# A change to a kernel

A Trainium2 kernel in raw Bass. Each change is traced through the code before it is run; then its result is given, and at the end why.

## The inputs

From the reference program:

~~~python
D_MODEL = 1024
BATCH = 1
SEQ = 256
DEPTH = 2
MIX_WIDTH = D_MODEL
N_MIX_GROUPS = 4
GROUP_WIDTH = MIX_WIDTH // N_MIX_GROUPS
HEAD_DIM = 64
N_HEADS_G = GROUP_WIDTH // HEAD_DIM
NORM_EPS = 1e-6
NEG_INF = -1e30
ROPE_THETA = 500000.0
ROPE_DIMS = HEAD_DIM // 4
RET_THETA = 10000.0
RET_CHUNK = 128
MOBA_BLOCK = 256
MOBA_TOPK = 3
SSM_D_INNER = GROUP_WIDTH
SSM_HEADDIM = 64
SSM_HEADS = SSM_D_INNER // SSM_HEADDIM
SSM_NGROUPS = 2
SSM_D_STATE = 128
SSM_CONV = 4
SSM_CHUNK = 256
SSM_CONV_CH = SSM_D_INNER + 2 * SSM_NGROUPS * SSM_D_STATE
NSA_CMP_BLOCK = 32
NSA_CMP_STRIDE = 16
NSA_CMP_HIDDEN = 256
NSA_SLC_BLOCK = 64
NSA_SLC_TOPK = 16
NSA_WINDOW = 512
NSA_FORCE_BONUS = 1e6
PEER_HEADS = 8
PEER_NKEYS = 128
PEER_EXPERTS = PEER_NKEYS * PEER_NKEYS
PEER_KEY_DIM = 128
PEER_TOPK = 16
PEER_TOKEN_BLOCK = 128
Q_BLOCK = 128
SEQ_MULTIPLE = 256
IN_COLS = sum(w for _, w in IN_SPLITS)
kernel_name = 'hybrid_ret_moba_ssd_nsa_peer'
_drawn_inputs = setup_inputs
def setup_inputs(seed: int = 0) -> dict:
    key = jax.random.key(seed)
    k = jax.random.split(key, 23)
    f32 = jnp.float32
    L = DEPTH
    def normal(kk, shape, scale):
        return scale * jax.random.normal(kk, shape, f32)
    def gain(kk, shape):
        return 1.0 + 0.05 * jax.random.normal(kk, shape, f32)
    flat_cmp = NSA_CMP_BLOCK * HEAD_DIM
    dt0 = jnp.exp(jax.random.uniform(k[7], (L, SSM_HEADS), f32, math.log(1e-3), math.log(1e-1)))
    return {
        'x': normal(k[0], (BATCH, SEQ, D_MODEL), 1.0),
        'norm_mix': gain(k[1], (L, D_MODEL)),
        'w_in': normal(k[2], (L, D_MODEL, IN_COLS), D_MODEL ** -0.5),
        'ret_norm': gain(k[3], (L, GROUP_WIDTH)),
        'ssm_conv_w': normal(k[4], (L, SSM_CONV, SSM_CONV_CH), SSM_CONV ** -0.5),
        'ssm_conv_b': normal(k[5], (L, SSM_CONV_CH), 0.02),
        'ssm_dt_bias': dt0 + jnp.log(-jnp.expm1(-dt0)),
        'ssm_a_log': jnp.log(jax.random.uniform(k[8], (L, SSM_HEADS), f32, 1.0, 16.0)),
        'ssm_d': gain(k[9], (L, SSM_HEADS)),
        'ssm_norm': gain(k[10], (L, SSM_D_INNER)),
        'nsa_pe_k': normal(k[11], (L, NSA_CMP_BLOCK, HEAD_DIM), 0.1),
        'nsa_w1_k': normal(k[12], (L, flat_cmp, NSA_CMP_HIDDEN), flat_cmp ** -0.5),
        'nsa_w2_k': normal(k[13], (L, NSA_CMP_HIDDEN, HEAD_DIM), NSA_CMP_HIDDEN ** -0.5),
        'nsa_pe_v': normal(k[14], (L, NSA_CMP_BLOCK, HEAD_DIM), 0.1),
        'nsa_w1_v': normal(k[15], (L, flat_cmp, NSA_CMP_HIDDEN), flat_cmp ** -0.5),
        'nsa_w2_v': normal(k[16], (L, NSA_CMP_HIDDEN, HEAD_DIM), NSA_CMP_HIDDEN ** -0.5),
        'w_out': normal(k[17], (L, MIX_WIDTH, D_MODEL), MIX_WIDTH ** -0.5),
        'norm_ffn': gain(k[18], (L, D_MODEL)),
        'peer_wq': normal(k[19], (L, D_MODEL, PEER_HEADS * 2 * PEER_KEY_DIM), D_MODEL ** -0.5),
        'peer_keys': normal(k[20], (L, PEER_HEADS, 2, PEER_NKEYS, PEER_KEY_DIM), PEER_KEY_DIM ** -0.5),
        'peer_u': normal(k[21], (L, PEER_EXPERTS, D_MODEL), D_MODEL ** -0.5),
        'peer_v': normal(k[22], (L, PEER_EXPERTS, D_MODEL), PEER_HEADS ** -0.5),
        'norm_final': gain(k[6], (D_MODEL,)),
    }
def setup_inputs(seed=0):
    import zlib
    import numpy as np
    out = dict(_drawn_inputs(seed))
    spreads = {}
    factors = {'nsa_pe_k': 4.192}
    for name, (base, spread) in spreads.items():
        noise = np.random.default_rng([zlib.crc32(name.encode()), seed]).standard_normal(out[name].shape)
        drawn = base * np.exp(spread * noise) if base else spread * noise
        out[name] = jnp.asarray(drawn.astype(out[name].dtype))
    for name, factor in factors.items():
        out[name] = (out[name] * factor).astype(out[name].dtype)
    return out
~~~

## The kernel

This version passes the check below. Parts that the changes do not touch are left out, as marked.

~~~python
from contextlib import ExitStack
import numpy as np
import concourse.bass as bass
from concourse import mybir
F32 = mybir.dt.float32
F32R = mybir.dt.float32r
F16 = mybir.dt.float16
U32 = mybir.dt.uint32
ALU = mybir.AluOpType
ACT = mybir.ActivationFunctionType
AX = mybir.AxisListType
P = 128
DEPTH, SEQ, D = 2, 256, 1024
TT = SEQ // P
DC = D // P
HD, NH = 64, 4
GW = HD * NH
# ... lines 18 to 23 left out
CHUNKS = CMP_LEN * HD // P
# ... lines 25 to 60 left out
GATE, DT, K_WIN, V_WIN, K_CMP, V_CMP, K_SLC, V_SLC = 0, 12, 128, 192, 256, 320, 384, 448
NSA_Q, MOBA_Q, MOBA_K, MOBA_V, RET_Q, RET_K, RET_V, RET_G, SSM_Z = (256 * i for i in range(2, 11))
YW = 11 * 256
CONSTS = {}
_at = 0
for _name, _width in (("ident", 128), ("tri", 384), ("negk", 384), ("negq", 384), ("gamma", 16),
# ... lines 67 to 79 left out
def shape_constants():
# ... lines 81 to 86 left out
    put("ident", np.eye(P))
# ... lines 88 to 94 left out
    put("gamma", np.concatenate([np.exp(rise), np.exp(-rise) * HD ** -0.5], 2))
# ... lines 96 to 101 left out
    cr, sr = rope(HD, 10000.0)
# ... lines 103 to 116 left out
def bc(ap, axis, n):
    u = ap.unsqueeze(axis)
    shape = list(u.shape)
    shape[axis] = n
    return u.broadcast_to(shape)
# ... lines 122 to 125 left out
class Signals:
    def __init__(self, sem):
# ... lines 128 to 148 left out
        self.roped = sem("roped")
        self.da_ready = sem("da_ready")
        self.tr_done = sem("tr_done")
        self.tr_evac = sem("tr_evac")
# ... lines 153 to 179 left out
        self.w_mul = sem("w_mul")
        self.pair_done = sem("pair_done")
        self.vlo_ready = sem("vlo_ready")
def program(nc, x_t, stream, params, consts, w_last, out_t):
    ctx = ExitStack()
    with ctx:
        def sb(name, shape, dt=F32):
            return ctx.enter_context(nc.sbuf_tensor(name, shape, dt))
        x_in = [ctx.enter_context(nc.semaphore(f"x_in{k}")) for k in range(4)]
        cn_in = ctx.enter_context(nc.semaphore("cn_in"))
        stored = ctx.enter_context(nc.semaphore("stored"))
        wf_in = ctx.enter_context(nc.semaphore("wf_in"))
        f_var = ctx.enter_context(nc.semaphore("f_var"))
        f_rs = ctx.enter_context(nc.semaphore("f_rs"))
        f_step = ctx.enter_context(nc.semaphore("f_step"))
        f_out = ctx.enter_context(nc.semaphore("f_out"))
        s_ones = ctx.enter_context(nc.semaphore("s_ones"))
        id_in = ctx.enter_context(nc.semaphore("id_in"))
        p_sq = ctx.enter_context(nc.semaphore("p_sq"))
        dt_abs = ctx.enter_context(nc.semaphore("dt_abs"))
        dt_one = ctx.enter_context(nc.semaphore("dt_one"))
        dt_ln = ctx.enter_context(nc.semaphore("dt_ln"))
        hid_tr = ctx.enter_context(nc.semaphore("hid_tr"))
# ... lines 203 to 209 stand in the diff
        vb_ready = ctx.enter_context(nc.semaphore("vb_ready"))
        acs_done = ctx.enter_context(nc.semaphore("acs_done"))
        cs_ready = ctx.enter_context(nc.semaphore("cs_ready"))
        cs_exp = ctx.enter_context(nc.semaphore("cs_exp"))
        xc_ready = ctx.enter_context(nc.semaphore("xc_ready"))
        seg_exp = ctx.enter_context(nc.semaphore("seg_exp"))
        rt_sub = ctx.enter_context(nc.semaphore("rt_sub"))
        rt_exp = ctx.enter_context(nc.semaphore("rt_exp"))
        rt_tr = ctx.enter_context(nc.semaphore("rt_tr"))
        g_rs = ctx.enter_context(nc.semaphore("g_rs"))
        cs_done = ctx.enter_context(nc.semaphore("cs_done"))
        dve_step = ctx.enter_context(nc.semaphore("dve_step"))
        def signals_of(layer):
            return Signals(lambda name: ctx.enter_context(nc.semaphore(f"{name}_{layer}")))
        signals = [signals_of(layer) for layer in range(DEPTH)]
        X = sb("X", [P, TT, D])
        WF = sb("WF", [P, D])
        ring = sb("ring", [P, SLOTS, PIECE])
        HX = sb("HX", [P, 2, DC, SEQ], F32R)
        HH, HL = HX[:, 0, :, :], HX[:, 1, :, :]
        WH = sb("WH", [P, 2, PIECE], F32R)
        WL = sb("WL", [P, 2, PIECE], F32R)
        G = sb("G", [P, KEYS, SEQ])
# ... lines 233 to 236 left out
        NS = sb("NS", [P, 16])
        ssum = NS[:, 0:4].rearrange("p (t h) -> p t h", t=TT)
        mean, root, rs, nt = (NS[:, i:i + TT] for i in (4, 6, 8, 10))
# ... lines 240 to 245 left out
        PS = ctx.enter_context(nc.psum_tensor("PS", [P, 8, 512], F32))
        def cn(name, lo=0, hi=None):
            a, b = CONSTS[name]
            return CN[:, a + lo:(b if hi is None else a + hi)]
        def pr(name, lo=0, hi=None):
            a, b = PARAMS[name]
            return PR[:, a + lo:(b if hi is None else a + hi)]
        ident = cn("ident")
        Gf = G[:, :, :].rearrange("p e t -> p (e t)")
        used = [0]
        def region(width):
            lo = used[0]
            used[0] += width
            assert used[0] <= KEYS * SEQ
            return Gf[:, lo:lo + width]
        Y = region(TT * YW).rearrange("p (t n) -> p t n", t=TT)
        XC = region(6 * SEQ).rearrange("p (b n) -> p b n", b=6)
        XS = region(TT * GW).rearrange("p (t n) -> p t n", t=TT)
        XDT = region(TT * GW).rearrange("p (t n) -> p t n", t=TT)
        T = region(12 * SEQ).rearrange("p (b n) -> p b n", b=12)
        TQ_NSA, TQ_MOBA, TK_MOBA, TQ_RET, TK_RET, TK_WIN, TK_SLC = 0, 2, 4, 6, 8, 10, 11
        SC4 = [region(NH * 384).rearrange("p (h n) -> p h n", h=NH) for _ in range(2)]
        PT = [region(NH * 384).rearrange("p (h n) -> p h n", h=NH) for _ in range(2)]
        SEG = region(NH * 384).rearrange("p (h n) -> p h n", h=NH)
        GS = region(2 * 384).rearrange("p (g n) -> p g n", g=2)
# ... lines 271 to 277 stand in the diff
        BL = region(2 * CHUNKS * 32).rearrange("p (s j c) -> p s j c", s=2, j=CHUNKS)
        HV = region(2 * 2 * P).rearrange("p (s b h c) -> p s b h c", s=2, b=2, h=NH)
        HID = region(2 * 2 * P).rearrange("p (s n) -> p s n", s=2)
        KC = region(CPAD)
        VB = region(GW).rearrange("p (h n) -> p h n", h=NH)
        CS = region(TT * NH * CPAD).rearrange("p (t h c) -> p t h c", t=TT, h=NH)
        CP = region(TT * P).rearrange("p (t n) -> p t n", t=TT)
        SM = region(256)
        _s = [0]
        def small(n):
            lo = _s[0]
            _s[0] += n
            assert _s[0] <= 256
            return SM[:, lo:lo + n]
        mx = small(8)
        negm = [small(8) for _ in range(3)]
        rsum = [small(8) for _ in range(3)]
        rinv = [small(8) for _ in range(3)]
        cmx, csum, cinv = small(8), small(8), small(8)
        gate = small(24)
# ... lines 298 to 305 stand in the diff
        QT = late(0, 4096).rearrange("p (b n) -> p b n", b=16)
        S = late(4096, 4096).rearrange("p (t b n) -> p t b n", t=TT, b=16)
        CAND = [late(8192 + 2048 * t, 2048).rearrange("p (h n) -> p h n", h=HEADS) for t in range(TT)]
        EQ = late(0, 2048).rearrange("p (h k a) -> p h k a", h=HEADS, k=TOPK)
        EQ2 = late(2048, 2048).rearrange("p (h k a) -> p h k a", h=HEADS, k=TOPK)
        V16 = late(14336, 512).rearrange("p (t b k) -> p t b k", t=TT, b=16)
        I16 = late(14848, 512).rearrange("p (t b k) -> p t b k", t=TT, b=16).bitcast(U32)
        VC = late(15360, 256).rearrange("p (t h k) -> p t h k", t=TT, h=HEADS)
        PC = late(15616, 256).rearrange("p (t h k) -> p t h k", t=TT, h=HEADS).bitcast(U32)
        late_s = late(15872, 512)
        PAB = late_s[:, 0:128].bitcast(U32).rearrange("p (h k) -> p h k", h=HEADS)
        esum = late_s[:, 128:144]
        RT = late(12544, 768).rearrange("p (t k n) -> p t k n", t=TT, k=3)
        iota_ps = PS[:, 3, 0:TOPK]
        v_ps = PS[:, 3, 16:16 + P].rearrange("p (h k) -> p h k", h=HEADS)
        i_ps = PS[:, 3, 256:256 + 2 * P].rearrange("p (h e k) -> p e h k", h=HEADS, e=2)
        O2 = OH[:, :, 0:OW]
        O1 = OH[:, :, OW:OW + 2 * P]
        iota3 = IOB[:, 0:3 * IW].rearrange("p (a b) -> p a b", a=3)
        iota1 = IOB[:, 3 * IW:3 * IW + P]
        w_whole = PS[:, 2:4, 3 * P:4 * P]
        w_part = [PS[:, 2:4, a * P:(a + 1) * P] for a in range(2)]
        GH, GL = HH, HL
        bank = [PS[:, b, :] for b in range(8)]
        def h_part(k, c):
            return bank[H_BANK[k][c // 2]][:, c % 2 * SEQ:(c % 2 + 1) * SEQ]
        with nc.Block() as block:
            @block.sync
            def _(sp):
# ... lines 335 to 337 left out
                sp.dma_start(cn("ident"), consts[:, 0:P]).then_inc(id_in, 16)
# ... lines 339 to 374 left out
            def _(pool):
                for layer in range(DEPTH):
# ... lines 377 to 384 left out
                    for q, n in enumerate(pieces):
# ... lines 386 to 416 left out
            def _(pe):
                for layer in range(DEPTH):
# ... lines 419 to 423 left out
                    def spin(o, n):
                        for _ in range(n):
# ... lines 426 to 437 left out
                    def by_column(u, b, first=0):
                        for k in range(2):
# ... lines 440 to 443 left out
                            for i, c in enumerate(range(DC)):
# ... lines 445 to 485 left out
                    sets = [0]
                    def turn(blocks):
                        k = sets[0]
                        if k >= 2:
                            pe.wait_ge(L.tr_evac, k - 1)
                        for i, b in enumerate(blocks):
                            mm = nc.tensor.transpose(bank[2 + k % 2][:, i * P:(i + 1) * P], b, ident)
                        mm.then_inc(L.tr_done, 1)
                        sets[0] += 1
                    def columns(c):
                        return [Y[:, t, c + i * P:c + (i + 1) * P] for i in range(2) for t in range(TT)]
# ... lines 497 to 505 left out
                        else:
                            nc.tensor.matmul(o[:, 0:256], a[:, 0:P], b[:, 0:SEQ], start=True, stop=True)
                            mm = nc.tensor.matmul(o[:, 256:384], a[:, P:SEQ], b[:, P:SEQ], start=True, stop=True)
                        mm.then_inc(L.sc_done, 1)
                        scored[0] += 1
                    def half(block, h):
                        return T[(h % 2) * HD:(h % 2) * HD + HD, block, :]
                    def values(weights, v, b=6):
                        for h in range(NH):
                            w, vh = weights(h), v(h)
                            nc.tensor.matmul(bank[b][:, h * HD:(h + 1) * HD], w[:, 0:P], vh[0], start=True, stop=True)
                            o = bank[b][:, 256 + h * HD:256 + (h + 1) * HD]
                            nc.tensor.matmul(o, w[:, P:2 * P], vh[0], start=True, stop=False)
                            mm = nc.tensor.matmul(o, w[:, 2 * P:3 * P], vh[1], start=False, stop=True)
                        mm.then_inc(L.pv_done, 1)
                    def y_values(c, step):
                        return lambda h: [Y[:, t, c + h * step:c + h * step + HD] for t in range(TT)]
                    def turn_group(buf, g):
                        for h in range(NH):
                            pe.wait_ge(L.exp_done, 8 * g + 2 * h + 2)
                            turn([buf[:, h, i * P:(i + 1) * P] for i in range(3)])
                    if layer == 0:
                        pe.wait_ge(s_ones, 1)
                        spin(h_part(0, 0)[:, 0:P], 13)
# ... lines 530 to 538 stand in the diff
                    pe.wait_ge(L.roped, 2)
                    turn(columns(NSA_Q))
                    for g in range(2):
                        scores(XC[:, 2 + g, :], XC[:, 4 + g, :], False)
                    def compress(m):
                        i, k = m // 4, m % 4
                        if k == 0:
                            pe.wait_ge(padded, 2 * layer + 1)
                            pe.wait_ge(L.blocks_ready, i + 1)
                        w = piece(slot_of_w1(m)).rearrange("p (j m) -> p j m", j=CHUNKS // 4)
                        for j in range(CHUNKS // 4):
                            mm = nc.tensor.matmul(bank[7][32 * j:32 * j + 32, i * 256:(i + 1) * 256],
                                                  BL[:, i, CHUNKS // 4 * k + j, :], w[:, j, :],
                                                  start=(k == 0), stop=(k == 3), tile_position=(0, 32 * j))
                        mm.then_inc(L.piece_done, 1)
                    def two_scores(key, h):
                        for i in (h, h + 1):
                            scores(half(TQ_NSA + i // 2, i), half(key, i), True)
                    dta_t = dta.rearrange("p (t h) -> p t h", t=TT)
                    tri = cn("tri")
                    def acr(pair):
                        for i in range(2):
                            h = 2 * pair + i
                            nc.tensor.matmul(bank[6][:, i * SEQ:(i + 1) * SEQ], DA[:, 0, h, :], tri[:, 0:SEQ],
# ... lines 563 to 567 left out
                    pe.wait_ge(L.tr_evac, 4)
# ... lines 569 to 598 left out
                    values(lambda h: SEG[:, h, :], lambda h: [XDT[:, t, h * HD:(h + 1) * HD] for t in range(TT)])
                    project(14, (1,))
                    compress(7)
                    pe.wait_ge(L.tr_evac, 8)
# ... lines 603 to 609 left out
                    pe.wait_ge(L.roped, 3)
                    turn(columns(MOBA_Q))
                    turn(columns(MOBA_K))
# ... lines 613 to 617 left out
                    for b in range(2):
                        mm = nc.tensor.matmul(bank[7][:, 96:160], HV[:, 1, b, :, :].rearrange("p h c -> p (h c)"),
                                              pr("w2v", b * HD, (b + 1) * HD), start=(b == 0), stop=(b == 1))
                    mm.then_inc(kcvc_done, 1)
                    pe.wait_ge(L.tr_evac, 14)
# ... lines 623 to 631 left out
                    for h in range(NH):
                        for t in range(TT):
                            at_ = 256 + (2 * t + h // 2) * CPAD
                            mm = nc.tensor.matmul(bank[7 - h % 2][:, at_:at_ + CPAD],
                                                  half(TQ_NSA + h // 2, h)[:, t * P:(t + 1) * P],
                                                  KC[(h % 2) * HD:(h % 2) * HD + HD, :], start=True, stop=True)
# ... lines 638 to 640 left out
                    pe.wait_ge(L.roped, 4)
                    turn(columns(RET_Q))
                    turn(columns(RET_K))
                    project(17, (0,))
                    pe.wait_ge(cs_exp, layer + 1)
                    turn([CS[:, t, :, :].rearrange("p h c -> p (h c)") for t in range(TT)])
                    pe.wait_ge(L.tr_evac, 16)
# ... lines 648 to 650 left out
                    pe.wait_ge(L.tr_evac, 17)
# ... lines 652 to 658 left out
                    values(lambda h: SC4[1][:, h, :], y_values(RET_V, HD), 7)
                    pe.wait_ge(L.tr_evac, 21)
                    pe.wait_ge(L.pv_evac, 4)
                    values(lambda h: PT[0][:, h, :], y_values(MOBA_V, HD))
                    def m_turn(k, ready, n):
# ... lines 664 to 667 left out
                        for i in range(2):
                            for t in range(TT):
                                at = (2 * i + t) * P
                                mm = nc.tensor.transpose(bank[2 + k % 2][:, at:at + P],
                                                         M[:, t, (c + i) * P:(c + i + 1) * P], ident)
# ... lines 673 to 797 left out
                    for k in range(3):
                        for t in range(TT):
                            o = bank[k][:, t * P:(t + 1) * P] if k < 2 else w_whole[:, t, :]
                            mm = nc.tensor.transpose(o, RT[:, t, k, :], ident)
# ... lines 802 to 857 left out
            def _(act):
# ... lines 859 to 865 left out
                for layer in range(DEPTH):
# ... lines 867 to 883 left out
                    def take(n, next_too=True):
# ... lines 885 to 893 left out
                        dst = Y[:, :, c:c + 256]
# ... lines 895 to 903 left out
                    def taken(dst, width=512):
                        k = turned[0]
                        act.wait_ge(L.tr_done, k + 1)
# ... lines 907 to 910 left out
                    def exps(g, buf, heads=range(NH)):
                        act.wait_ge(L.negm_ready, g + 1)
                        for h in heads:
                            for t in range(TT):
                                s = buf[:, h, 0:P] if t == 0 else buf[:, h, P:3 * P]
                                k = t * NH + h
                                nc.scalar.activation(s, s, ACT.Exp, bias=negm[g][:, k:k + 1], scale=HD ** -0.5,
                                                     accum_out=rsum[g][:, k:k + 1]).then_inc(L.exp_done, 1)
                    def probabilities(buf):
                        for h in range(NH):
                            taken(buf[:, h, :], 384).then_inc(L.tr_evac, 1)
# ... lines 922 to 928 left out
                    rough_root(mean, root, L.var_ready, L.rs_ready, 1)
# ... lines 930 to 942 left out
                    act.wait_ge(L.tr_done, 1)
                    for s in range(2):
                        nc.scalar.copy(K2[0:HD, s, :], bank[2][0:HD, s * SEQ:(s + 1) * SEQ])
                        cp = nc.scalar.copy(K2[HD:P, s, 0:SEQ - 1], bank[2][HD:P, s * SEQ + 1:(s + 1) * SEQ])
                    cp.then_inc(L.tr_evac, 1)
                    turned[0] += 1
                    taken(T[:, TK_WIN:TK_WIN + 2, :]).then_inc(L.tr_evac, 1)
# ... lines 950 to 956 left out
                    nc.scalar.activation(gate.rearrange("p (t k) -> p t k", t=TT), Y[:, :, GATE:GATE + 12],
# ... lines 958 to 960 left out
                    taken(XS[:, :, :]).then_inc(L.tr_evac, 1)
                    taken(T[:, TQ_NSA:TQ_NSA + 2, :]).then_inc(L.tr_evac, 1)
# ... lines 963 to 988 left out
                    nc.scalar.activation(HV[:, 1, :, :, 0:NCMP], bc(hid[:, 1], 2, NH), ACT.Gelu).then_inc(L.hid_ready, 1)
                    taken(T[:, TQ_MOBA:TQ_MOBA + 2, :]).then_inc(L.tr_evac, 1)
                    taken(T[:, TK_MOBA:TK_MOBA + 2, :]).then_inc(L.tr_evac, 1)
# ... lines 992 to 995 left out
                    taken(T[:, TQ_RET:TQ_RET + 2, :]).then_inc(L.tr_evac, 1)
                    taken(T[:, TK_RET:TK_RET + 2, :]).then_inc(L.tr_evac, 1)
                    act.wait_ge(cs_ready, layer + 1)
                    nc.scalar.activation(CS[:, :, :, :], CS[:, :, :, :], ACT.Exp, scale=HD ** -0.5).then_inc(cs_exp, 1)
                    upper(2 * PROJ.index(17) + 1)
                    taken(CP[:, :, :], 256).then_inc(L.tr_evac, 1)
# ... lines 1002 to 1017 left out
                    rough_root(rvar, rroot, L.g_var, g_rs, 1)
                    rough_root(gvar, groot[:, 0:4], L.g_var, g_rs, 2)
# ... lines 1020 to 1031 left out
                    rough_root(mean, root, L.var_ready, L.rs_ready, 2)
# ... lines 1033 to 1159 left out
                            for s in range(SLOTS):
                                high_v(r, s)
                                high_g((s + 1) % SLOTS, r * SLOTS + (s + 1))
                    rounds_out(1, HK // SLOTS - 1)
                    act.wait_ge(L.pair_done, HK // 2)
                    rounds_out(HK // SLOTS - 1, TILES // SLOTS - 1)
                    for s in range(SLOTS):
                        high_v0(TILES - SLOTS + s)
                        if s < SLOTS - 1:
                            high_g(s + 1, TILES - SLOTS + s + 1)
                    nc.scalar.activation(NS[:, 12:13], ident[:, 0:1], ACT.Sqrt)
                    for k in range(4):
                        squares(k // 2, k % 2, 4 + k + 1)
                act.wait_ge(f_var, 1)
                nc.scalar.activation(root, mean, ACT.Sqrt).then_inc(f_rs, 1)
            @block.vector
            def _(dve):
                nc.vector.memset(ones[:, :], 1.0).then_inc(s_ones, 1)
                n = [0]
                for layer in range(DEPTH):
                    L = signals[layer]
                    last = signals[layer - 1]
                    def step(ins):
                        n[0] += 1
# ... lines 1184 to 1189 stand in the diff
                        return V.scalar_tensor_tensor(out=r, in0=t, scalar=1.5, in1=r, op0=ALU.add, op1=ALU.mult)
                    def add_x(t, h, b):
                        V.tensor_tensor(X[:, t, h * 512:h * 512 + 512], X[:, t, h * 512:h * 512 + 512], bank[b],
                                        ALU.add).then_inc(L.x_added, 1)
                    def norm(k, weight):
                        if k == 1:
                            dve.wait_ge(L.sq_ready, 4)
                        elif layer > 0:
                            dve.wait_ge(last.sq_ready, 8)
                        else:
                            dve.wait_ge(p_sq, 4)
                            dve.wait_ge(id_in, 16)
                        V.scalar_tensor_tensor(out=mean, in0=ssum[:, :, 0], scalar=EPS, in1=ssum[:, :, 1], op0=ALU.add,
                                               op1=ALU.add).then_inc(L.var_ready, 1)
                        dve.wait_ge(L.var_ready, k + 1)
                        dve.wait_ge(L.rs_ready, k + 1)
                        step(V.reciprocal(rs, root))
                        step(newton(mean, rs, nt))
                        for t in range(TT):
                            V.tensor_scalar(DG[:, t, :], ident, rs[:, t:t + 1], None, ALU.mult).then_inc(L.diag_ready, 1)
                        if k == 0:
                            dve.wait_ge(L.s_par, 16)
                        for c in range(DC):
                            if c % 2 == 0:
# ... lines 1214 to 1231 left out
                    def rope(y, cos, sin, half, heads):
# ... lines 1233 to 1235 left out
                        c = bc(cos.rearrange("p (t d) -> p t d", t=TT), 2, heads)
                        s = bc(sin.rearrange("p (t d) -> p t d", t=TT), 2, heads)
# ... lines 1238 to 1240 left out
                        return V.tensor_tensor(y, a, b, ALU.add)
                    def gated(k, col):
                        dve.wait_ge(L.z_exp, k + 2)
                        V.scalar_tensor_tensor(out=TB[:, 512 * k:512 * k + 512].rearrange("p (t n) -> p t n", t=TT),
                                               in0=bank[(len(PROJ) - 2 + k) % 2].rearrange("p (t n) -> p t n", t=TT),
                                               scalar=1.0, in1=Y[:, :, col:col + GW], op0=ALU.add,
                                               op1=ALU.mult).then_inc(silu_done, 1)
                    def masked(buf, first, hs):
                        for h in hs:
                            dve.wait_ge(L.sc_done, first + h + 1)
                            V.tensor_tensor(buf[:, h, :], bank[4 + h % 2][:, 0:384], cn("negq"), ALU.add).then_inc(L.sc_evac, 1)
                    def maxima(g, buf, first):
# ... lines 1253 to 1255 left out
                        V.tensor_scalar(negm[g], mx, -(HD ** -0.5), None, ALU.mult).then_inc(L.negm_ready, 1)
                    def heads(flat):
                        return flat.rearrange("p (t h d) -> p t h d", t=TT, h=NH)
                    def columns(f8):
                        return bc(f8.rearrange("p (t h) -> p t h", t=TT), 3, HD)
                    def m_part(c):
                        return M[:, :, c:c + GW].rearrange("p t (h d) -> p t h d", h=NH)
                    def nsa_factor(g, kind):
                        dve.wait_ge(L.exp_done, 8 * g + 8)
                        step(V.reciprocal(rinv[g], rsum[g]))
# ... lines 1266 to 1273 left out
                        nc.vector.tensor_copy(iota3[:, :, 0:IC], cn("iota").rearrange("p (a b) -> p a b", a=3))
                        step(nc.vector.tensor_copy(iota1, cn("iota", 0, P)))
                    conv = pr("conv_w", 0, 30)
                    step(V.tensor_scalar(conv, conv, 0.5, None, ALU.mult))
                    w = pr("conv_w").rearrange("p (b j) -> p b j", b=6)
                    for u in range(N_XBC):
                        dve.wait_ge(L.piece_done, 2 * u + 2)
                        src = bank[u % 2].rearrange("p (k n) -> p k n", k=2)
                        for k in range(2):
                            b = 2 * u + k
                            ins = V.tensor_scalar(XC[:, b, :], src[:, k, :], w[:, b, CONV - 1:CONV],
                                                  pr("conv_b", b, b + 1), ALU.mult, ALU.add)
                        step(ins)
                        for late in range(1, CONV):
                            for k in range(2):
                                b = 2 * u + k
                                ins = V.scalar_tensor_tensor(out=XC[:, b, late:SEQ], in0=src[:, k, 0:SEQ - late],
                                                             scalar=w[:, b, CONV - 1 - late:CONV - late],
                                                             in1=XC[:, b, late:SEQ], op0=ALU.mult, op1=ALU.add)
                            if late < CONV - 1:
                                step(ins)
                            else:
                                ins.then_inc(L.conv_ready, 1)
# ... lines 1297 to 1306 stand in the diff
                    V.tensor_tensor(dte, dtx, dtz, ALU.min).then_inc(dt_abs, 1)
                    dve.wait_ge(L.tr_evac, 1)
                    for s, pe_name in enumerate(("pe_k", "pe_v")):
                        k2 = K2[:, s, :].rearrange("p (c j e) -> p e j c", e=2, j=CMP_STRIDE // 2)
                        for hi in range(2):
                            src = k2[:, 0, :, hi:hi + NCMP]
                            ins = V.tensor_tensor(BL[:, s, 8 * hi:8 * hi + 8, 0:NCMP], src,
                                                  bc(pr(pe_name, 8 * hi, 8 * hi + 8), 2, NCMP), ALU.add)
                            if hi == 1:
                                ins.then_inc(L.blocks_ready, 1)
                    for u in range(N_XBC):
                        dve.wait_ge(conv_tanh, N_XBC * layer + u + 1)
                        ins = V.scalar_tensor_tensor(out=XC[:, 2 * u:2 * u + 2, :],
                                                     in0=bank[4 + u].rearrange("p (k n) -> p k n", k=2), scalar=1.0,
                                                     in1=XC[:, 2 * u:2 * u + 2, :], op0=ALU.add, op1=ALU.mult)
                    ins.then_inc(xc_ready, 1)
                    dve.wait_ge(L.evac, 3)
                    rope(Y[:, :, NSA_Q:NSA_Q + GW].rearrange("p t (b n) -> p t b n", n=HD)[:, :, :, 0:ROPE16],
                         cn("c16"), cn("s16"), ROPE16 // 2, NH).then_inc(L.roped, 1)
                    dve.wait_ge(dt_exp, 2 * layer + 1)
                    V.tensor_scalar(dtu, dte, 1.0, None, ALU.add).then_inc(dt_one, 1)
                    dve.wait_ge(dt_one, layer + 1)
                    step(V.tensor_scalar(dtd, dtu, -1.0, None, ALU.add))
                    step(V.tensor_scalar(dtz, dtd, 0.0, None, ALU.is_equal))
                    step(V.tensor_tensor(dtd, dtd, dtz, ALU.add))
                    step(V.reciprocal(dtd, dtd))
# ... lines 1333 to 1336 left out
                    step(V.tensor_tensor(dtl, dtl, dtz, ALU.add))
# ... lines 1338 to 1340 left out
                    step(V.tensor_tensor(dtx, dtx, dtl, ALU.add))
                    dve.wait_ge(dt_exp, 2 * layer + 2)
                    step(V.tensor_scalar(avec, avec, -1.0, None, ALU.mult))
                    V.tensor_tensor(dta.rearrange("p (t h) -> p t h", t=TT), x8, bc(avec, 1, TT), ALU.mult).then_inc(L.da_ready, 1)
                    dve.wait_ge(L.da_ready, 1)
                    V.tensor_copy(DA[:, :, :, :], bc(dta.rearrange("p (t h) -> p t h", t=TT), 3, P)).then_inc(L.da_ready, 1)
                    def decays(pair):
                        dve.wait_ge(L.acr_done, pair + 1)
                        for i in range(2):
                            h = 2 * pair + i
                            V.scalar_tensor_tensor(out=SEG[:, h, 0:256], in0=bank[6][:, i * SEQ:(i + 1) * SEQ],
                                                   scalar=acs[:, h:h + 1], in1=cn("negk", 0, 256),
                                                   op0=ALU.subtract, op1=ALU.add)
                            V.scalar_tensor_tensor(out=SEG[:, h, 256:384], in0=bank[6][:, i * SEQ + P:(i + 1) * SEQ],
                                                   scalar=acs[:, 4 + h:5 + h], in1=cn("negk", 256, 384),
                                                   op0=ALU.subtract, op1=ALU.add).then_inc(L.seg_ready, 1)
                    def rope_ret(k):
                        y = Y[:, :, RET_Q + k * GW:RET_Q + k * GW + GW].rearrange("p t (b n) -> p t b n", n=HD)
                        step(rope(y, cn("cr"), cn("sr"), HD // 2, NH))
                        g = cn("gamma").rearrange("p (t b) -> p t b", t=TT)[:, :, k * NH:k * NH + NH]
                        return V.tensor_tensor(y, y, bc(g, 3, HD), ALU.mult)
# ... lines 1362 to 1369 left out
                    step(V.tensor_scalar(gate, gate, 1.0, None, ALU.add))
                    step(V.reciprocal(gate, gate))
# ... lines 1372 to 1377 left out
                    dve.wait_ge(L.tr_evac, 3)
# ... lines 1379 to 1381 left out
                    rope(Y[:, :, MOBA_Q:MOBA_Q + 2 * GW].rearrange("p t (b n) -> p t b n", n=HD)[:, :, :, 0:ROPE16],
                         cn("c16"), cn("s16"), ROPE16 // 2, 2 * NH).then_inc(L.roped, 1)
                    dve.wait_ge(seg_exp, layer + 1)
                    V.tensor_tensor(SEG[:, :, :].rearrange("p (g h) n -> p g h n", g=2),
                                    SEG[:, :, :].rearrange("p (g h) n -> p g h n", g=2), bc(GS[:, :, :], 2, 2),
                                    ALU.mult).then_inc(L.ps_ready, 1)
                    step(V.tensor_tensor(heads(yb), heads(XS[:, :, :].rearrange("p t n -> p (t n)")),
                                         bc(bc(pr("ssm_d"), 2, HD), 1, TT), ALU.mult))
                    dve.wait_ge(L.roped, 3)
# ... lines 1391 to 1393 left out
                    V.tensor_tensor(ya, bank[6].rearrange("p (t n) -> p t n", t=TT), yb.rearrange("p (t n) -> p t n", t=TT),
                                    ALU.add).then_inc(L.pv_evac, 1)
                    dve.wait_ge(L.evac, 8)
                    rope_ret(1).then_inc(L.roped, 1)
# ... lines 1398 to 1402 left out
                    V.tensor_tensor(VB[:, :, :], bc(bank[7][:, 96:160], 1, NH), bc(cn("blkd"), 2, HD),
# ... lines 1404 to 1407 left out
                    dve.wait_ge(L.roped, 4)
# ... lines 1409 to 1411 left out
                    step(V.tensor_tensor(m_part(768), m_part(768), heads(TA[:, 0:512]), ALU.add))
                    cs_e = CS[:, :, :, :].rearrange("p t (i e) c -> p e t i c", e=2)
                    dve.wait_ge(cs_done, 2 * layer + 2)
                    for e in range(2):
                        V.tensor_tensor(cs_e[:, e], bank[7 - e][:, 256:384].rearrange("p (t i c) -> p t i c", t=TT, i=2),
                                        bc(cn("cmpneg").rearrange("p (t c) -> p t c", t=TT), 2, 2), ALU.add).then_inc(L.b6_free, 1)
# ... lines 1418 to 1420 left out
                    V.tensor_tensor(cs8, cs8, bc(cmx, 2, CPAD), ALU.subtract).then_inc(cs_ready, 1)
                    gated(0, RET_G)
                    dve.wait_ge(cs_exp, layer + 1)
                    step(V.tensor_reduce(csum, cs8, AX.X, ALU.add))
                    step(V.reciprocal(cinv, csum))
                    c8 = cinv.rearrange("p (t h) -> p t h", t=TT)
                    step(V.tensor_tensor(c8, c8, bc(cn("any"), 2, NH), ALU.mult))
# ... lines 1428 to 1431 left out
                                        ALU.mult).then_inc(L.sc_evac, 1)
                    dve.wait_ge(L.pv_done, 4)
                    V.tensor_tensor(heads(TA[:, 0:512]), heads(bank[6]), columns(cinv), ALU.mult).then_inc(L.pv_evac, 1)
                    dve.wait_ge(L.pv_evac, 4)
                    V.tensor_tensor(m_part(768), m_part(768), heads(TA[:, 0:512]), ALU.add).then_inc(L.m_ready, 1)
                    gated(1, SSM_Z)
                    dve.wait_ge(L.pv_evac, 4)
                    dve.wait_ge(silu_done, 2 * layer + 2)
                    ra, rb = TB[:, 1024:1536], TB[:, 1536:2048]
                    dve.wait_ge(L.pv_done, 5)
                    V.tensor_copy(ra, bank[7]).then_inc(L.pv_evac, 1)
                    dve.wait_ge(L.pv_evac, 5)
                    step(V.tensor_tensor(rb, ra, ra, ALU.mult))
                    step(V.tensor_reduce(rvar, rb.rearrange("p (k n) -> p k n", n=HD), AX.X, ALU.add))
                    V.tensor_scalar(rvar, rvar, 1.0 / HD, EPS, ALU.mult, ALU.add).then_inc(L.g_var, 1)
                    step(V.tensor_tensor(ya, ya, TB[:, 512:1024].rearrange("p (t n) -> p t n", t=TT), ALU.mult))
                    lower_m(0)
                    step(V.tensor_tensor(yb.rearrange("p (t n) -> p t n", t=TT), ya, ya, ALU.mult))
                    step(V.tensor_reduce(gvar, yb.rearrange("p (k n) -> p k n", n=P), AX.X, ALU.add))
                    V.tensor_scalar(gvar, gvar, 1.0 / P, EPS, ALU.mult, ALU.add).then_inc(L.g_var, 1)
                    nsa_factor(2, None)
                    dve.wait_ge(L.pv_done, 6)
                    V.tensor_tensor(m_part(256), heads(bank[6]), columns(rinv[2]), ALU.mult).then_inc(L.pv_evac, 1)
                    step(V.tensor_tensor(ra, ra, TB[:, 0:512], ALU.mult))
# ... lines 1456 to 1467 stand in the diff
                    lower_m(2)
                    lower_m(3)
                    dve.wait_ge(L.piece_done, 2 * WQ0 - 1)
                    add_x(0, 0, OUT_BANK[0])
                    add_x(1, 0, OUT_BANK[2])
                    dve.wait_ge(L.half_done, 1)
                    add_x(0, 1, OUT_BANK[1])
                    dve.wait_ge(L.piece_done, 2 * WQ0)
                    add_x(1, 1, OUT_BANK[3])
                    norm(1, "norm_ffn")
                    def halves(dst, b):
                        return V.tensor_reduce(dst, bank[b].rearrange("p (a n) -> p n a", a=2), AX.X, ALU.add)
                    for k in range(2 * N_WQ):
                        dve.wait_ge(L.piece_done, 2 * WQ0 + k + 1)
                        halves(QT[:, k, :], QT_BANK[k % 4]).then_inc(L.qt_evac, 1)
                    def fold(k):
                        dve.wait_ge(L.piece_done, U0 + k + 1)
                        halves(G[:, k, :], WIDE_BANK[k % 4]).then_inc(L.folded, 1)
                    def top16(rows, vals, idxs):
                        for r, v in zip(rows, vals):
                            ins = V.max(v[:, 0:8], r)
                        step(ins)
                        for r, v, i in zip(rows, vals, idxs):
# ... lines 1491 to 1506 left out
                    for t in range(TT):
# ... lines 1508 to 1511 left out
                        step(V.tensor_tensor(CAND[t].rearrange("p h (a b) -> p h a b", a=TOPK),
                                             bc(v[:, 0], 3, TOPK), bc(v_ps, 2, TOPK), ALU.add))
# ... lines 1514 to 1516 left out
                        V.tensor_tensor(VC[:, t, :, :], VC[:, t, :, :], bc(esum[:, 0:8], 2, TOPK),
                                        ALU.subtract).then_inc(rt_sub, 1)
                        for e in range(2):
# ... lines 1520 to 1523 left out
                            step(V.tensor_tensor(EQ, bc(PAB, 3, TOPK), bc(bc(iota_ps, 1, TOPK), 1, HEADS),
                                                 ALU.is_equal))
                            step(V.tensor_tensor(EQ2, EQ, bc(i_ps[:, e], 2, TOPK),
                                                 ALU.mult))
                            V.tensor_reduce(RT[:, t, e, :].rearrange("p (h k) -> p h k", h=HEADS), EQ2, AX.X,
                                            ALU.add).then_inc(L.rt_ready, 1)
                            dve.wait_ge(L.rt_ready, 2 * t + e + 1)
                    dve.wait_ge(rt_exp, layer + 1)
                    for t in range(TT):
                        step(V.tensor_reduce(esum[:, 0:8], VC[:, t, :, :], AX.X, ALU.add))
                        step(V.reciprocal(esum[:, 8:16], esum[:, 0:8]))
                        V.tensor_tensor(RT[:, t, 2, :].rearrange("p (h k) -> p h k", h=HEADS), VC[:, t, :, :],
                                        bc(esum[:, 8:16], 2, TOPK), ALU.mult).then_inc(L.rt_ready, 1)
# ... lines 1537 to 1547 left out
                    def one_hot(g):
                        for i in range(4):
# ... lines 1550 to 1552 left out
                            parts = PS[:, 2 + t // P, 0:2 * P].rearrange("p (a n) -> p a n", a=2)[:, :, t % P]
                            ins = V.scalar_tensor_tensor(out=O1[:, slot, :].rearrange("p (a n) -> p a n", a=2),
                                                         in0=bc(iota1, 1, 2), scalar=slotT[:, 0, t:t + 1],
                                                         in1=bc(parts, 2, P), op0=ALU.is_equal, op1=ALU.mult)
# ... lines 1557 to 1609 left out
                nc.vector.scalar_tensor_tensor(out=mean, in0=ssum[:, :, 0], scalar=EPS, in1=ssum[:, :, 1], op0=ALU.add,
                                               op1=ALU.add).then_inc(f_var, 1)
                dve.wait_ge(f_var, 1)
                dve.wait_ge(f_rs, 1)
                nc.vector.reciprocal(rs, root).then_inc(f_step, 1)
# ... lines 1615 to 1620 left out
                nc.vector.scalar_tensor_tensor(out=rs, in0=nt, scalar=1.5, in1=rs, op0=ALU.add,
# ... lines 1622 to 1628 left out
    L, k, n = w.shape
    return w.reshape(L, DC, P, n // P, P).transpose(0, 3, 2, 1, 4).reshape(L, n // P, P, PIECE)
def by_token(w):
    L = w.shape[0]
    return w.reshape(L, 2, DC // 2, P, 256).transpose(0, 1, 3, 2, 4).reshape(L, 2, P, PIECE)
def lay_out(inp):
    f = {k: np.asarray(v) for k, v in inp.items()}
    L = DEPTH
    w_in = f["w_in"]
    off, at = {}, 0
    for name, width in (("ret_q", GW), ("ret_k", GW), ("ret_v", GW), ("ret_g", GW), ("moba_q", GW), ("moba_k", GW),
                        ("moba_v", GW), ("z", GW), ("xbc", 768), ("dt", 4), ("nsa_q", GW), ("k_cmp", HD),
                        ("v_cmp", HD), ("k_slc", HD), ("v_slc", HD), ("k_win", HD), ("v_win", HD), ("gate", 12)):
# ... lines 1642 to 1645 left out
    for name, c in (("gate", GATE), ("dt", DT), ("k_win", K_WIN), ("v_win", V_WIN)):
# ... lines 1647 to 1653 left out
    for i, name in enumerate(("nsa_w1_k", "nsa_w1_v")):
# ... lines 1655 to 1657 left out
    for k, (c, _) in enumerate(M_PAIRS):
# ... lines 1659 to 1680 left out
    w2k = f["nsa_w2_k"].reshape(L, 2, P, 1, HD)
    put("w2k", np.broadcast_to(w2k, (L, 2, P, 2, HD)).transpose(0, 2, 1, 3, 4))
    put("w2v", f["nsa_w2_v"].reshape(L, 2, P, HD).transpose(0, 2, 1, 3))
# ... lines 1684 to 1700 left out
~~~

## The check

Each version is built for the chip and then run in the instruction-level simulator with its race detector on. The run must end, and the outputs must be finite and agree with the reference within bounds. A version can fail by a data race, a semaphore race, a deadlock, NaN or inf, wrong values, a read of memory that it has not written, or a refusal by the build. The simulator fills memory that was never written with NaN and refuses most reads of bytes that still belong to an earlier tile.

## Change 1, to the kernel above

~~~diff
--- before.py
+++ after.py
@@ -203,7 +203,6 @@
         padded = ctx.enter_context(nc.semaphore("padded"))
         silu_done = ctx.enter_context(nc.semaphore("silu_done"))
         conv_tanh = ctx.enter_context(nc.semaphore("conv_tanh"))
-        dup_ready = ctx.enter_context(nc.semaphore("dup_ready"))
         dt_exp = ctx.enter_context(nc.semaphore("dt_exp"))
         kcvc_done = ctx.enter_context(nc.semaphore("kcvc_done"))
         kc_ready = ctx.enter_context(nc.semaphore("kc_ready"))
@@ -271,7 +270,6 @@
         DA = region(TT * NH * P).rearrange("p (t h n) -> p t h n", t=TT, h=NH)
         Mf = region(TT * D)
         M = Mf.rearrange("p (t n) -> p t n", t=TT)
-        DUP = region(TT * 6 * P).rearrange("p (t b e n) -> p t b e n", t=TT, b=6, e=2)
         TA = region(1024)
         TB = region(2048)
         K2 = region(2 * SEQ).rearrange("p (s n) -> p s n", s=2)
@@ -298,8 +296,9 @@
         dtx, dte, dtu, dtl, dtd, dtz, dta = (small(8) for _ in range(7))
         avec = small(4)
         acs = small(8)
-        gvar, grs = small(4), small(4)
-        rvar, rrs, gnt, rroot, groot = (small(8) for _ in range(5))
+        grs = small(4)
+        rrs, rroot, groot = (small(8) for _ in range(3))
+        rvar, rnt, gvar, gnt = PS[:, 7, 0:8], PS[:, 7, 8:16], PS[:, 7, 16:20], PS[:, 7, 20:24]
         rbase = 64 * SEQ
         def late(lo, width):
             return Gf[:, rbase + lo:rbase + lo + width]
@@ -530,9 +529,11 @@
                     h_turn(0)
                     for n in (0, 1, 2, 3, 4, 5):
                         project(n)
-                    pe.wait_ge(dup_ready, 2 * layer + 2)
-                    turn([DUP[:, t, b, :, :].rearrange("p e n -> p (e n)") for b in (2, 3) for t in range(TT)])
-                    turn([DUP[:, t, b, :, :].rearrange("p e n -> p (e n)") for b in (0, 4) for t in range(TT)])
+                    def twice(c, t):
+                        return bc(Y[:, t, c:c + HD], 1, 2)
+                    pe.wait_ge(L.roped, 1)
+                    turn([twice(c, t) for c in (K_CMP, V_CMP) for t in range(TT)])
+                    turn([twice(c, t) for c in (K_WIN, K_SLC) for t in range(TT)])
                     project(6)
                     pe.wait_ge(xc_ready, layer + 1)
                     turn([XC[:, b, t * P:(t + 1) * P] for t in range(TT) for b in range(2)])
@@ -1184,6 +1185,10 @@
                         ins.then_inc(dve_step, 1)
                         dve.wait_ge(dve_step, n[0])
                     V = nc.vector
+                    def newton_ps(v, r, t):
+                        step(V.scalar_tensor_tensor(out=t, in0=v, scalar=-0.5, in1=r, op0=ALU.mult, op1=ALU.mult))
+                        step(V.tensor_tensor(t, t, r, ALU.mult))
+                        return V.scalar_tensor_tensor(out=r, in0=t, scalar=1.5, in1=r, op0=ALU.add, op1=ALU.mult)
                     def newton(v, r, t):
                         step(V.tensor_tensor(t, r, r, ALU.mult))
                         step(V.scalar_tensor_tensor(out=t, in0=t, scalar=-0.5, in1=v, op0=ALU.mult, op1=ALU.mult))
@@ -1297,10 +1302,6 @@
                     dve.wait_ge(L.evac, 2)
                     rope(Y[:, :, K_WIN:K_WIN + 384].rearrange("p t (b n) -> p t b n", n=P)[:, :, :, 0:ROPE16],
                          cn("c16"), cn("s16"), ROPE16 // 2, 3).then_inc(L.roped, 1)
-                    dve.wait_ge(L.roped, 1)
-                    for e in range(2):
-                        V.tensor_copy(DUP[:, :, :, e, :],
-                                      Y[:, :, K_WIN:K_WIN + 384].rearrange("p t (b n) -> p t b n", n=HD)).then_inc(dup_ready, 1)
                     x8 = dtx.rearrange("p (t h) -> p t h", t=TT)
                     step(V.tensor_tensor(x8, Y[:, :, DT:DT + NH], bc(pr("dt_bias"), 1, TT), ALU.add))
                     step(V.tensor_scalar(dtz, dtx, -1.0, None, ALU.mult))
@@ -1456,12 +1457,12 @@
                     dve.wait_ge(L.g_var, 1)
                     dve.wait_ge(g_rs, 2 * layer + 1)
                     step(V.reciprocal(rrs, rroot))
-                    step(newton(rvar, rrs, gnt))
+                    step(newton_ps(rvar, rrs, rnt))
                     V.tensor_tensor(m_part(0), heads(ra), columns(rrs), ALU.mult).then_inc(L.m_ready, 1)
                     lower_m(1)
                     dve.wait_ge(g_rs, 2 * layer + 2)
                     step(V.reciprocal(grs, groot[:, 0:4]))
-                    step(newton(gvar, grs, gnt[:, 0:4]))
+                    step(newton_ps(gvar, grs, gnt))
                     V.tensor_tensor(ya.rearrange("p t (g n) -> p t g n", g=2),
                                     ya.rearrange("p t (g n) -> p t g n", g=2),
                                     bc(grs.rearrange("p (t g) -> p t g", t=TT), 3, P), ALU.mult).then_inc(L.m_ready, 1)
~~~

### Trace

1. Hunks in order.
 - Semaphore `dup_ready` goes.
 - Region `DUP`, TT*6*P = 1536 columns of `Gf`, goes; every later region moves down by 1536.
 - `rvar`, `gvar`, `gnt` and new `rnt` become views of `PS` bank 7, columns 0:24; `grs`, `rrs`, `rroot`, `groot` stay in `SM`.
 - PE: the wait on `dup_ready` becomes `pe.wait_ge(L.roped, 1)`; eight transposes read `Y` through the zero-step view `twice`.
 - DVE: new `newton_ps`.
 - DVE: the wait on `roped` and two copies into `DUP` go.
 - DVE: the two gated norms use `newton_ps`.

2. Block selection. The old copy cut `Y[:, :, K_WIN:K_WIN + 384]` into six blocks of 64: K_WIN 128, V_WIN 192, K_CMP 256, V_CMP 320, K_SLC 384, V_SLC 448. Old blocks (2, 3) are K_CMP, V_CMP, and (0, 4) are K_WIN, K_SLC. The new lists name the same blocks, with t innermost. For i = 0..3 the outputs are columns 0:128, 128:256, 256:384, 384:512 of bank 2, then bank 3. `K2[0:HD, s, :]` still finds the first copy in rows 0..63 and `K2[HD:P, ...]` the second. The values match.

3. Is the operand legal? `bc(Y[:, t, c:c + HD], 1, 2)` gives [128, 2, 64] with steps 0 and 1 after the partition dim, so 128 columns. The partition dim steps one row, which the Trainium skill's SBUF page requires, and later dims are element steps. The output is [128, 128] fp32. Whether the builder's transpose method takes a three-dim input against a two-dim output is not printed; no printed line refuses it.

4. Ordering of the `Y` reads. DVE does `dve.wait_ge(L.evac, 2)`, then `rope(...).then_inc(L.roped, 1)` with the increment on the last add. PE at `roped >= 1` therefore follows the final rope write and, through DVE, the same evacuation that the old copies relied on. V_CMP is unroped and covered by that evacuation. `L.roped` is per layer, so the value 1 holds in both layers. The next PE wait on it is 2, from the NSA_Q rope. Later overwrites of `Y` come after ACT's `act.wait_ge(L.tr_done, 1)` and the rest of the layer's mixer.

5. The removed DVE wait. After the rope comes `step(V.tensor_tensor(x8, Y[:, :, DT:DT + NH], ...))`, which reads columns 12:16, not the roped ones. The rope scratch is next overwritten by the NSA_Q rope, two `step` waits later on the same FIFO engine. Nothing printed on DVE reads the roped K columns again. This closes.

6. Region shift. Taking CPAD = 32 from the 128-wide `CS` transpose: Y ends at 5632, XC 7168, XS 7680, XDT 8192, T 11264, SC4 14336, PT 17408, SEG 18944, GS 19712, DA 20736, M 22784. New: TA 22784–23808, TB to 25856, K2 26368, BL 27392, HV 27904, HID 28416, KC 28448, VB 28704, CS 28960, CP 29216, SM 29472. `late` views are fixed: S 20480–24576 now covers M and the start of TB as well as TA; CAND covers 24576–28672; RT at 28928–29696 now lies over CS's tail, CP and SM. Are any of these live then? They are mixer values consumed before `norm(1, ...)`, and the late writes follow that norm. ACT's later writes to `G` already overwrite the whole area, so nothing was kept across them. Space shrinks. Left-out pool waits for the next layer's padding cannot be checked.

7. `newton_ps` operands. The instructions read (v PSUM, r SBUF), then (t PSUM, r SBUF), then (t PSUM, r SBUF). Each has one PSUM tensor input, within the limit of one that the Trainium skill's PSUM page states. Writes there are fp32. Algebra: t = -0.5·v·r, then t·r, then r·(t + 1.5), equal to the old Newton step. Shapes: rvar/rnt 8, gvar/gnt 4. The first two instructions are stepped and the caller steps the third.

8. First write of bank 7 by these names. `V.tensor_copy(ra, bank[7]).then_inc(L.pv_evac, 1)` follows `pv_done >= 5`; DVE waits for `pv_evac` 5 before the reduce into `rvar`. PE's `values(..., 7)` is finished and its product is copied out. The next PE user of bank 7 depends on OUT_BANK and later bank lists, which are left out.

9. Bank 7 between ACT and DVE. ACT runs `rough_root(rvar, rroot, L.g_var, g_rs, 1)`, then `rough_root(gvar, groot[:, 0:4], L.g_var, g_rs, 2)`. The first waits for `g_var` 1 and reads `rvar`, now bank 7, on all 128 partitions. DVE, after giving `g_var` 1, goes on: the `ya` multiply, `lower_m(0)`, the `yb` square, then `step(V.tensor_reduce(gvar, ...))`, a write to bank 7, all partitions. Does anything hold DVE until ACT has read `rvar`? The printed wait `dve.wait_ge(g_rs, 2 * layer + 1)` stands only later, after `nsa_factor(2, None)`. The stepped waits are on DVE's own semaphore.

10. Could the left-out `lower_m(0)` supply the order? If it waits on ACT work issued after the two adjacent roots, that work sits behind `rough_root(gvar)`, which waits for `g_var` 2, which DVE gives only after `lower_m(0)`; that would be a cycle in the passing version. So any ACT work it waits on precedes the `rvar` root. A root semaphore wait inside it is not printed, and the later explicit `g_rs` wait suggests none.

11. A second pair. After `g_rs >= 2 * layer + 1`, DVE runs `newton_ps(rvar, rrs, rnt)`, reading and writing bank 7. ACT's next root reads `gvar` in bank 7 as soon as `g_var` is 2, already given. DVE waits for `g_rs` 2 only after `lower_m(1)`. Here too the same bank and quadrants are used by two engines with no order. The byte ranges are disjoint (0:16 against 16:20), but the PSUM page of the Trainium skill says any two engines on one bank × quadrant at once collide, disjoint columns and reads alike. In SBUF the disjoint ranges made this harmless.

12. Weighing. The transposes, aliases and operand rules close as far as printed. The lasting fault is the unordered ACT and DVE use of bank 7, twice per layer, present in layer 0 already. It bites if the check judges banks or the two accesses meet in time; a byte-level check would let it by. Forecast: a PSUM bank conflict is reported as a race, with a pass the main alternative.

Verdict before the run: it fails with a data race (chance of passing: 36 in 100).

### Result

The version was refused by the build.

~~~text
AssertionError: matmul: the stationary operand (lhsT) lowers to [[32768, 128], [0, 2], [1, 64]], which must be a [K, M] pattern with exactly one free dimension (got 3 dims including the partition dim); slice or rearrange lhsT so its free dims merge (the compiler back end: "RHS AP can only have one free dimension")
  line 1698, in kernel: program(nc, *args)
  line 415, in program: @block.tensor
  line 535, in _: turn([twice(c, t) for c in (K_CMP, V_CMP) for t in range(TT)])
  line 491, in turn: mm = nc.tensor.transpose(bank[2 + k % 2][:, i * P:(i + 1) * P], b, ident)
~~~

## Trying a fix

The build stops at line 535, `turn([twice(c, t) for c in (K_CMP, V_CMP) for t in range(TT)])`, and line 491 in `turn` hands the view to `nc.tensor.transpose`. The input of a transpose is its stationary operand. `bc(Y[:, t, c:c + HD], 1, 2)` lowers to [[32768, 128], [0, 2], [1, 64]]: 128 partitions, a repeat with step 0, then 64 columns. Steps 0 and 1 cannot merge into one free dimension, so three dims remain where two are allowed. The added `twice` sets this off; the old `DUP` blocks were dense and merged to 128 columns. The second call, with K_WIN and K_SLC, has the same slip. A repair can feed plain 64-column slices and still fill both output halves. Doing that at the two calls keeps `DUP` and `dup_ready` removed.

~~~diff
--- before.py
+++ after.py
@@ -530,9 +530,17 @@
                     for n in (0, 1, 2, 3, 4, 5):
                         project(n)
-                    def twice(c, t):
-                        return bc(Y[:, t, c:c + HD], 1, 2)
+                    def turn_twice(cols):
+                        o = bank[2 + sets[0] % 2]
+                        for i, c in enumerate(cols):
+                            for t in range(TT):
+                                at = (TT * i + t) * P
+                                for e in range(2):
+                                    mm = nc.tensor.matmul(o[e * HD:(e + 1) * HD, at:at + P], Y[:, t, c:c + HD], ident,
+                                                          start=True, stop=True, tile_position=(0, e * HD))
+                        mm.then_inc(L.tr_done, 1)
+                        sets[0] += 1
                     pe.wait_ge(L.roped, 1)
-                    turn([twice(c, t) for c in (K_CMP, V_CMP) for t in range(TT)])
-                    turn([twice(c, t) for c in (K_WIN, K_SLC) for t in range(TT)])
+                    turn_twice((K_CMP, V_CMP))
+                    turn_twice((K_WIN, K_SLC))
                     project(6)
                     pe.wait_ge(xc_ready, layer + 1)
~~~

Each stationary operand is now [128, 64] with one free dimension, and an identity matmul writes its transpose to rows 0 to 63 and again to 64 to 127. Banks, columns and `tr_done` counts stay as before; these are sets 0 and 1, which `turn` also issues without a wait. New risks are the 64-column tile position and fp32 rounding. The larger risk is bank 7, hidden until now: ACT reads `rvar` or `gvar` unordered against DVE, and later PE writes are left out. Chance of passing: 57 in 100.

The patched version failed with a data race.

~~~text
PsumBankConflict: PSUM bank conflict (core 0): DVE WRITE(PS) and the earlier Activation READ(PS) both use PSUM bank 7, partitions 0-31, and nothing orders them: the earlier instruction is Activation instruction #120 and engine DVE is only synchronized with Activation instructions through #119. Two engines may not access one 2048-byte PSUM bank within the same 32-partition quadrant at the same time, reads included and whether or not their bytes overlap (here partitions 0-127 on Activation and 0-127 on DVE): the bank is one single-ported RAM per partition and the hardware does not arbitrate. On trn2 the NEFF runs to completion and NRT reports TRAINIUM_NC_ERROR_TYPE_PSUM_COLLISION (NRT_EXEC_COMPLETED_WITH_ERR, code 1004), a colliding read can return corrupted data and a colliding Activation or DVE write is mostly dropped; measured for every pairing of a PE write, an Activation read or write and a DVE read or write in one block, clean across quadrants and across banks. Order the two with a semaphore wait, or put them on different banks. (neuron-cc's scheduler fences such pairs, in a pass
~~~

### A second try, on top of the first

The first fault is gone: the build accepted the identity matmuls and the run reached a fault it had hidden, foreseen in trace steps 9 and 11. DVE's write and Activation instruction #120's read meet in PSUM bank 7, while DVE is ordered only through #119. Likely #120 is the root of `rvar`: DVE gives `g_var` 1, goes on, and writes `gvar` into bank 7 without waiting for `g_rs`. The `rvar, rnt, gvar, gnt = PS[:, 7, ...]` line set it off. Step 11's pair has the same slip: ACT's root of `gvar` may run while `newton_ps(rvar, rrs, rnt)` uses bank 7. A repair that keeps the variances in bank 7 needs both roots ordered against DVE. Waiting for the first root before the `gvar` reduction, and for the second before the `rvar` step, does that and keeps the variances in PSUM. The message's end is cut.

~~~diff
--- before.py
+++ after.py
@@ -1457,4 +1457,5 @@
                     lower_m(0)
                     step(V.tensor_tensor(yb.rearrange("p (t n) -> p t n", t=TT), ya, ya, ALU.mult))
+                    dve.wait_ge(g_rs, 2 * layer + 1)
                     step(V.tensor_reduce(gvar, yb.rearrange("p (k n) -> p k n", n=P), AX.X, ALU.add))
                     V.tensor_scalar(gvar, gvar, 1.0 / P, EPS, ALU.mult, ALU.add).then_inc(L.g_var, 1)
@@ -1464,5 +1465,5 @@
                     step(V.tensor_tensor(ra, ra, TB[:, 0:512], ALU.mult))
                     dve.wait_ge(L.g_var, 1)
-                    dve.wait_ge(g_rs, 2 * layer + 1)
+                    dve.wait_ge(g_rs, 2 * layer + 2)
                     step(V.reciprocal(rrs, rroot))
                     step(newton_ps(rvar, rrs, rnt))
~~~

DVE now touches bank 7 only before `g_var` 1, between `g_rs` 1 and `g_var` 2, and after `g_rs` 2, so neither printed root meets it. A deadlock is unlikely: ACT's first read came before the reported write, and the second root stands next in ACT's order with `g_var` 2 already given. The main risk is PE: if the left-out `OUT_BANK` holds 7, an output matmul may meet the newton steps or overwrite the variances. Chance of passing: 62 in 100.

The patched version passed the check.

The last run confirms both repairs together: the identity matmuls build, and no bank conflict or deadlock remains. The patch cures both faults; it was not run on a chip. Neither new wait was tested alone. That #120 is the root of `rvar` stays a guess, since the body of `rough_root` is left out. The overlap of ACT's `gvar` root with DVE's `rvar` step is given up, and the later wait for `2 * layer + 2` is now redundant.

## Why change 1 failed

Two rules decide the case. The first comes from the build's message: the stationary operand of a matmul or transpose has exactly one free dimension. The removed `DUP` kept the two copies side by side, so its `rearrange("p e n -> p (e n)")` merged into one run of 128.

The second is the rule that step 11 names, and the first try's run reports it: two engines need an order wherever they use one bank in one quadrant, even on disjoint columns and even for reads. Before the change `rvar`, `gvar` and `gnt` lay in `SM`, in SBUF, where their separate bytes needed no order. The value waits on `g_var` and `g_rs` covered each variance for itself, but not one variance against the other.

On a chip. The build refuses this version, so no program exists and nothing reaches a chip.

The trace in hindsight. Step 3 went wrong. It found the right place and the right pattern, then closed on "no printed line refuses it". It applied the SBUF page's rule on partitions, which leaves later dims free, and did not ask which matmul operand the data becomes. The TensorE page gives a transpose as `out = in.T @ identity`, so the data stands in the lhsT place. The one-free-dim rule itself came with the message.

Steps 9 to 11 were right about the second fault. The build's refusal hid it at first, and the run of the first try then reported a conflict between DVE and ACT in bank 7. That message names one pair of accesses only; the other pair follows from the same rule and the printed waits. The patched version orders both pairs and passes. Step 12 repeated the closing of step 3 when it said that the transposes and operand rules close. Its forecast of a data race missed the first result, because the build refused the version before any run, but it fitted the next one.

Step 7 judged the operands of `newton_ps` legal from the limit of one PSUM tensor input. The patched version keeps those instructions and passes.

To carry over. When a copied buffer is replaced by a broadcast view feeding a TensorE transpose, write out the view's steps and check that its free dims merge into one, because the transposed data is the stationary operand. When small values move from SBUF to one PSUM bank, order every pair of accesses by two engines that share a 32-partition quadrant of it, even where their bytes are disjoint.
